# A change to a kernel

A Trainium2 kernel in Tile. Each change is traced through the code before it is run; then its result is given, and at the end why.

## The inputs

From the reference program:

~~~python
D_MODEL = 1024
BATCH = 1
SEQ = 512
DEPTH = 1
D_INNER = 2 * D_MODEL
D_ATTN = D_INNER // 2
D_SSM = D_INNER - D_ATTN
SB_HEAD_DIM = 64
SB_HEADS = D_ATTN // SB_HEAD_DIM
SSM_HEAD_DIM = 64
SSM_HEADS = D_SSM // SSM_HEAD_DIM
SSM_GROUPS = 2
SSM_STATE = 128
CONV_WIDTH = 4
SSD_CHUNK = 128
Q_BLOCK = 128
NORM_EPS = 1e-6
D_XBC = D_SSM + 2 * SSM_GROUPS * SSM_STATE
D_PROJ = 4 * D_ATTN + D_XBC + SSM_HEADS + D_SSM
DT_MIN = 1e-3
DT_MAX = 1e-1
DEPTH_2 = 2
ROPE_THETA = 500000.0
D_FF = 4 * D_MODEL
N_EVEN = (DEPTH_2 + 1) // 2
N_ODD = DEPTH_2 // 2
A_HEADS = 8
A_HEAD_DIM = 64
A_WIDTH = A_HEADS * A_HEAD_DIM
A_ROT_DIM = A_HEAD_DIM // 4
IDX_HEADS = 16
IDX_DIM = 64
TOPK_MAX = 256
B_GROUPS = 8
B_GROUP_DIM = 64
B_WIDTH = B_GROUPS * B_GROUP_DIM
CONV_WIDTH_2 = 3
EVEN_COLS = (A_WIDTH, A_WIDTH, A_WIDTH,
             IDX_HEADS * IDX_DIM, IDX_DIM, IDX_HEADS,
             B_WIDTH, B_WIDTH, B_WIDTH)
EVEN_IN_WIDTH = sum(EVEN_COLS)
EVEN_OUT_WIDTH = A_WIDTH + B_WIDTH
def setup_inputs(seed=0):
    out = dict(first_inputs(seed))
    for name, value in second_inputs(seed + 1).items():
        if name != "x":
            out[name + "_2"] = value
    return out
def setup_inputs(seed=0):
    import zlib
    import numpy as np
    out = dict(_drawn_inputs(seed))
    spreads = {}
    factors = {'conv_b': 4.149,
     'norm_mix_post_2': 3.173,
     'norm_ffn_pre_2': 3.345,
     'norm_ffn_post_2': 3.465,
     'odd_q_norm_2': 8.0,
     'odd_kv_norm_2': 4.819}
    for name, (base, spread) in spreads.items():
        noise = np.random.default_rng([zlib.crc32(name.encode()), seed]).standard_normal(out[name].shape)
        drawn = base * np.exp(spread * noise) if base else spread * noise
        out[name] = jnp.asarray(drawn.astype(out[name].dtype))
    for name, factor in factors.items():
        out[name] = (out[name] * factor).astype(out[name].dtype)
    return out
~~~

## The kernel

This version passes the check below. Parts that the changes do not touch are left out, as marked.

~~~python
import math
from contextlib import ExitStack
import numpy as np
import concourse.bass as bass
import concourse.tile as tile
from concourse import mybir
from concourse.masks import make_identity
F32 = mybir.dt.float32
F32R = mybir.dt.float32r
BF16 = mybir.dt.bfloat16
I32 = mybir.dt.int32
AF = mybir.ActivationFunctionType
ALU = mybir.AluOpType
PSUM = bass.MemoryType.PSUM
P = 128
S = 512
NT = S // P
D = 1024
KD = D // P
EPS = 1e-6
NEG = -1e30
HUGE = -3e38
MAGIC = 12582912.0
SILU_SET = "silu_and_others"
EXP_SET = "natural_log_exp_and_others"
WPRIO = 1
FEED0 = 2
RATE1 = 2
RATE2 = 1
RATE3 = 1
ND = 4
def bcast(ap, dims):
    return bass.AP(ap.tensor, ap.offset, [list(ap.ap[0])] + [list(d) for d in dims])
class Net:
    def __init__(self, ctx, tc, A, out, dbg=None, stop=None):
        self.ctx, self.tc, self.nc, self.A, self.out = ctx, tc, tc.nc, A, out
        self.dbg = dbg or {}
        self.stop = stop
        self.n = 0
        self.table = None
        self.table_users = []
        self.queue = []
        self.c = ctx.enter_context(tc.tile_pool(name="consts", bufs=1))
        self.w = ctx.enter_context(tc.tile_pool(name="weights", bufs=1))
        self.x = ctx.enter_context(tc.tile_pool(name="resid", bufs=KD))
        self.l = ctx.enter_context(tc.tile_pool(name="long", bufs=16))
        self.hp = ctx.enter_context(tc.tile_pool(name="operand", bufs=1))
        self.dr = ctx.enter_context(tc.tile_pool(name="dram", bufs=1, space=bass.MemoryType.DRAM))
        self.xT_dram = self.dr.tile([KD, P, S], F32, name="xT_dram")
        self.r = ctx.enter_context(tc.tile_pool(name="rinv", bufs=3))
        self.psd = ctx.enter_context(tc.tile_pool(name="psd", bufs=ND, space=PSUM))
        self.psa = ctx.enter_context(tc.tile_pool(name="psa", bufs=8 - ND, space=PSUM))
    def nm(self, s):
        self.n += 1
        return f"{s}_{self.n}"
    def t(self, pool, tag, shape=(P, S), dt=F32, **kw):
        return pool.tile(list(shape), dt, name=self.nm(tag), tag=tag, **kw)
    def bank(self, which="a"):
        return self.t(self.psa if which == "a" else self.psd, "ps" + which)
    def dump(self, name, ap, idx=None):
        if name in self.dbg:
            dst = self.dbg[name]
            self.nc.gpsimd.dma_start(dst if idx is None else dst[idx], ap)
    def use_table(self, name):
        i = self.nc.scalar.preload_act_table_set(name)
        for u in self.table_users:
            self.order(i, u)
        self.table, self.table_users = i, []
    def order(self, later, earlier):
        self.tc.add_manual_dep(
            later.ins,
            earlier.ins.name,
            mybir.DependencyInfo(mybir.DependencyClass.NoSync, mybir.DependencyReason.DATA),
            reason="table order",
        )
    def act(self, out, in_, func, **kw):
        i = self.nc.scalar.activation(out, in_, func, **kw)
        self.order(i, self.table)
        self.table_users.append(i)
        return i
    def wsplit(self, raw):
        n = 1
        for d in raw.shape[1:]:
            n *= d
        hi = self.w.tile([P, 1024], F32R, name=self.nm("whi"), tag="whi", bufs=3)[:, :n]
        lo = self.w.tile([P, 1024], F32R, name=self.nm("wlo"), tag="wlo", bufs=3)[:, :n]
        h, l = hi, lo
        if len(raw.shape) == 3:
            h, l = (a.rearrange("p (a b) -> p a b", a=raw.shape[1]) for a in (hi, lo))
        elif len(raw.shape) == 4:
            h, l = (a.rearrange("p (a b c) -> p a b c", a=raw.shape[1], b=raw.shape[2]) for a in (hi, lo))
        with self.tc.high_priority(WPRIO):
            self.split(raw, h, l)
        return hi, lo
    def wload(self, k0, kc, pieces):
        raw = self.w.tile([P, 2048], F32, name=self.nm("raw"), tag="raw", bufs=2)
        cw = sum(n for _, _, n in pieces)
        raw = raw[:, : kc * cw].rearrange("p (k f) -> p k f", k=kc)
        at = 0
        for src, c, n in pieces:
            with self.tc.high_priority(WPRIO):
                self.nc.sync.dma_start(
                    raw[:, :, at : at + n], src[k0 * P : (k0 + kc) * P, c : c + n].rearrange("(k p) f -> p k f", p=P)
                )
            at += n
        return raw
    def wtiles(self, src, k0, kc, c0, width):
        for u in range(c0, c0 + width, 256):
            cw = min(256, c0 + width - u)
            raw = self.wload(k0, kc, [(src, u, cw)])
            for m in range(0, cw, P):
                mw = min(P, cw - m)
                hi, lo = self.wsplit(raw[:, :, m : m + mw])
                h3, l3 = (a.rearrange("p (k f) -> p k f", k=kc) for a in (hi, lo))
                yield u + m - c0, mw, h3, l3
    def mm3(self, ps, wh, wl, rh, rl, first, last):
        mm = self.nc.tensor.matmul
        mm(ps, wh, rh, start=first, stop=False)
        mm(ps, wh, rl, start=False, stop=False)
        mm(ps, wl, rh, start=False, stop=last)
    def dense(self, *args, **kw):
        for _ in self.gdense(*args, **kw):
            pass
    def dense_tok(self, *args, **kw):
        for _ in self.gdense_tok(*args, **kw):
            pass
    def gdense(self, src, c0, width, rhs, cb, k0=0, order=None):
        kc = len(rhs)
        for col, mw, hi, lo in self.wtiles(src, k0, kc, c0, width):
            ps = self.bank("d")
            for n, k in enumerate(order or range(kc)):
                self.mm3(ps[:mw], hi[:, k, :], lo[:, k, :], rhs[k][0], rhs[k][1], n == 0, n == kc - 1)
                if n % 2:
                    yield
            cb(ps, col, mw)
        yield
    def feed(self, n=1):
        while n > 0 and self.queue:
            try:
                next(self.queue[0])
                n -= 1
            except StopIteration:
                self.queue.pop(0)
    def drain(self, n=0):
        while len(self.queue) > n:
            self.feed()
    def gdense_tok(self, src, c0, width, lhs, cb, cols=512, step=2, more=None):
        kc = len(lhs)
        src1, c1, w1 = more or (None, 0, 0)
        first = width
        width += w1
        for u in range(0, width, cols):
            cw = min(cols, width - u)
            banks = [self.bank("d" if i < ND else "a") for i in range(NT)]
            for ka in range(0, kc, 2 * step):
                kb = min(2 * step, kc - ka)
                pieces = [(src, c0 + u, max(0, min(cw, first - u)))]
                if u + cw > first:
                    pieces.append((src1, c1, u + cw - first))
                raw = self.wload(ka, kb, pieces)
                for kk in range(0, kb, step):
                    kn = min(step, kb - kk)
                    hi, lo = self.wsplit(raw[:, kk : kk + kn, :])
                    for i in range(NT):
                        for k in range(kn):
                            kg = ka + kk + k
                            lh, ll = lhs[kg]
                            sl = slice(i * P, (i + 1) * P)
                            ws = slice(k * cw, (k + 1) * cw)
                            o = banks[i][:, :cw]
                            mm = self.nc.tensor.matmul
                            mm(o, lh[:, sl], hi[:, ws], start=kg == 0, stop=False)
                            mm(o, lh[:, sl], lo[:, ws], start=False, stop=False)
                            mm(o, ll[:, sl], hi[:, ws], start=False, stop=kg == kc - 1)
                        if kg == kc - 1:
                            cb(banks[i], i, u, cw)
                        yield
        yield
    def split(self, src, hi, lo, scale=None):
        nc = self.nc
        if scale is None:
            nc.scalar.copy(hi, src)
            nc.vector.tensor_tensor(lo, src, hi.bitcast(F32), ALU.subtract)
        else:
            nc.scalar.activation(hi, src, AF.Copy, scale=scale)
            nc.vector.scalar_tensor_tensor(lo, src, scale, hi.bitcast(F32), ALU.mult, ALU.subtract)
    def pair(self, pool, tag):
        n = {"bufs": 10} if tag == "cqkv" else {}
        return self.t(pool, tag, dt=F32R, **n), self.t(pool, tag, dt=F32R, **n)
    def operand(self, k):
        tag, n = ("ha", 10) if k < 5 else ("hb", 6)
        return self.t(self.hp, tag, dt=F32R, bufs=n), self.t(self.hp, tag, dt=F32R, bufs=n)
    def rsqrt_bc(self, acc, width, out=None):
        ps = self.bank("a")
        self.nc.tensor.matmul(ps, self.ones, acc, start=True, stop=True)
        return self.rsqrt(ps, 1.0 / width)
    def rsqrt(self, ssq, scale):
        nc = self.nc
        ms = self.t(self.r, "ra", bufs=1)
        nc.vector.tensor_scalar(ms, ssq, scale, EPS, ALU.mult, ALU.add)
        y = self.t(self.r, "rr", bufs=2)
        self.rsqrt_of(y, ms)
        return y
    def rsqrt_of(self, y, ms):
        nc = self.nc
        self.act(y, ms, AF.Ln)
        self.act(y, y, AF.Exp, scale=-0.5)
        nc.vector.tensor_tensor(ms, ms, y, ALU.mult)
        nc.vector.scalar_tensor_tensor(ms, ms, -0.5, y, ALU.mult, ALU.mult)
        nc.vector.scalar_tensor_tensor(y, ms, 1.5, y, ALU.add, ALU.mult)
    def square_acc(self, acc, src, first, tmp_pool):
        if first:
            self.nc.scalar.activation(acc, src, AF.Square)
        else:
            q = self.t(tmp_pool, "sq", bufs=1)
            self.nc.scalar.activation(q, src, AF.Square)
            self.nc.vector.tensor_tensor(acc, acc, q, ALU.add)
    def constants(self, tmp):
        nc, A, c = self.nc, self.A, self.c
        self.ident = self.t(c, "ident", (P, P))
# ... lines 221 to 229 left out
        def tri(tag, value, other, base, sgn, dt):
            f = self.t(tmp, "trif", (P, P), bufs=2)
            nc.gpsimd.memset(f, value)
            nc.gpsimd.affine_select(
                out=f, in_=f, compare_op=ALU.is_ge, fill=other, base=base, pattern=[[-sgn, P]], channel_multiplier=sgn
            )
            if dt is F32:
                m = self.t(c, tag, (P, P))
            else:
                m = self.t(c, tag, (P, P), dt)
            nc.vector.tensor_copy(m, f)
            return m
# ... lines 242 to 245 left out
        def rows(items):
            n = sum(k for _, _, k in items)
            r = self.t(tmp, "rows", (P, P), bufs=2)
            col = self.t(c, self.nm("cols"), (P, n))
            at, where = 0, {}
            for name, src, k in items:
                nc.scalar.dma_start(r[at : at + k, :], src)
                where[name] = col[:, at : at + k]
                at += k
            return r, col, n, where
        def vec(a):
            return a.rearrange("o (k p) -> (o k) p", p=P)
# ... lines 258 to 294 left out
    def rope_tables(self):
        nc, c = self.nc, self.c
        NF = 24
        with self.tc.tile_pool(name="rope", bufs=1) as p:
# ... lines 299 to 316 left out
            for i in range(2):
                b = self.t(p, "pb", sh, BF16)
                nc.gpsimd.tensor_copy(b, rest)
                f = self.t(p, f"pc{i}", sh)
                nc.gpsimd.tensor_copy(f, b)
                nrest = self.t(p, f"pr{i}", sh)
                nc.gpsimd.tensor_tensor(nrest, rest, f, ALU.subtract)
                pieces.append(f)
                rest = nrest
# ... lines 326 to 340 left out
            def frac(x):
                nc.gpsimd.tensor_scalar(t2, x, MAGIC, -MAGIC, ALU.add, ALU.add)
                nc.gpsimd.tensor_tensor(x, x, t2, ALU.subtract)
            first = True
            for j in range(4):
# ... lines 346 to 362 left out
    def rope_finish(self):
        for t in (self.sin, self.cos):
            before = self.table_users[-1]
            self.order(self.act(t, t, AF.Sin, scale=6.283185), before)
    def start(self):
        nc, A = self.nc, self.A
        x2 = A["x"].rearrange("o (i p) d -> p (o i) d", p=P)
        w_ada = A["w_ada"].rearrange("o k f -> (o k) f")
        with self.tc.tile_pool(name="start", bufs=1) as p:
            xt = self.t(p, "xt", (P, NT, D))
            for i in range(NT):
                nc.sync.dma_start(xt[:, i, :], x2[:, i, :])
            self.constants(p)
            col = self.col
            ca = self.t(self.c, "cact", (P, 8))
            self.use_table(SILU_SET)
            self.act(ca, col["c"], AF.Silu)
            acc = self.t(p, "acc", (P, 2048))
            for k in range(KD):
                wk = self.t(p, "wada", (P, 2048), bufs=4)
                nc.sync.dma_start(wk, w_ada[k * P : (k + 1) * P, 0:2048])
                if k == 0:
                    nc.vector.tensor_scalar(acc, wk, ca[:, 0:1], None, ALU.mult)
                else:
                    nc.vector.scalar_tensor_tensor(acc, wk, ca[:, k : k + 1], acc, ALU.mult, ALU.add)
            ss = self.t(p, "ss", (P, NT))
            junk = self.t(p, "junk", (P, D))
            for i in range(NT):
                nc.scalar.activation(junk, xt[:, i, :], AF.Square, accum_out=ss[:, i : i + 1])
            ms = self.t(p, "ms", (P, NT))
            nc.vector.tensor_scalar(ms, ss, 1.0 / D, EPS, ALU.mult, ALU.add)
            half = self.t(p, "half", (P, NT))
            nc.gpsimd.memset(half, -0.5)
            y = self.t(p, "y", (P, NT))
            nc.gpsimd.tensor_tensor(y, ms, half, ALU.pow)
            nc.vector.tensor_tensor(ms, ms, y, ALU.mult)
            nc.vector.scalar_tensor_tensor(ms, ms, -0.5, y, ALU.mult, ALU.mult)
            nc.vector.scalar_tensor_tensor(y, ms, 1.5, y, ALU.add, ALU.mult)
            self.xT = []
            for k in range(KD):
                ps = self.bank("a")
                for i in range(NT):
                    nc.tensor.transpose(ps[:, i * P : (i + 1) * P], xt[:, i, k * P : (k + 1) * P], self.ident)
                xk = self.t(self.x, "xT")
                nc.scalar.copy(xk, ps)
                self.xT.append(xk)
            for i in range(NT):
                nc.vector.tensor_scalar(xt[:, i, :], xt[:, i, :], y[:, i : i + 1], None, ALU.mult)
            xn = []
            for k in range(KD):
                ps = self.bank("a")
                for i in range(NT):
                    nc.tensor.transpose(ps[:, i * P : (i + 1) * P], xt[:, i, k * P : (k + 1) * P], self.ident)
                xk = self.t(self.l, "L")
                nc.scalar.copy(xk, ps)
                xn.append(xk)
            pm = self.bank("d")
            for j in range(16):
                nc.tensor.matmul(pm[:, j : j + 1], acc[:, j * P : (j + 1) * P], self.ones[:, 0:1], start=True, stop=True)
            shift = self.t(self.c, "shift", (P, 8))
            gs = self.t(self.c, "gs", (P, 8))
            nc.vector.tensor_tensor(shift, pm[:, 0:8], col["b_ada"][:, 0:8], ALU.add)
            nc.vector.tensor_tensor(gs, pm[:, 8:16], col["b_ada"][:, 8:16], ALU.add)
            nc.vector.scalar_tensor_tensor(gs, gs, 1.0, col["g_in"], ALU.add, ALU.mult)
            self.ca = ca
            h = []
            for k in range(KD):
                hi, lo = self.operand(k)
                nc.scalar.activation(hi, xn[k], AF.Identity, scale=gs[:, k : k + 1], bias=shift[:, k : k + 1])
                nc.vector.tensor_scalar(xn[k], xn[k], gs[:, k : k + 1], shift[:, k : k + 1], ALU.mult, ALU.add)
                nc.vector.tensor_tensor(lo, xn[k], hi.bitcast(F32), ALU.subtract)
                self.dump("h", xn[k], k)
                h.append((hi, lo))
        return h
    def gate(self, p):
        nc, A = self.nc, self.A
        w_ada = A["w_ada"].rearrange("o k f -> (o k) f")
        acc = [self.t(p, "tmp", bufs=4) for _ in range(2)]
        for k in range(0, KD, 2):
            raw = self.w.tile([P, 2048], F32, name=self.nm("raw"), tag="raw", bufs=2)
            nc.sync.dma_start(
                raw.rearrange("p (k f) -> p k f", k=2),
                w_ada[k * P : (k + 2) * P, 2048:3072].rearrange("(k p) f -> p k f", p=P),
            )
            for kk in range(2):
                for q in range(2):
                    wk = raw[:, kk * D + q * 512 : kk * D + q * 512 + 512]
                    cc = self.ca[:, k + kk : k + kk + 1]
                    if k + kk == 0:
                        nc.vector.tensor_scalar(acc[q], wk, cc, None, ALU.mult)
                    else:
                        nc.vector.scalar_tensor_tensor(acc[q], wk, cc, acc[q], ALU.mult, ALU.add)
        pm = self.bank("a")
        for j in range(8):
            nc.tensor.matmul(
                pm[:, j : j + 1], acc[j // 4][:, (j % 4) * P : (j % 4 + 1) * P], self.ones[:, 0:1], start=True, stop=True
            )
        self.gatec = self.t(self.c, "gate", (P, 8))
        nc.vector.tensor_tensor(self.gatec, pm[:, 0:8], self.col["b_ada"][:, 16:24], ALU.add)
    def block1(self):
        nc, A, col, tc = self.nc, self.A, self.col, self.tc
        w_in = A["w_in"].rearrange("o k f -> (o k) f")
        with tc.tile_pool(name="ssd", bufs=1) as p:
            zs, za = [], []
            self.rope_tables()
            def cb_zs(ps, c, mw):
                z = self.t(self.l, "L")
                self.act(z, ps, AF.Silu)
                zs.append(z)
            for j in range(KD):
                nc.sync.dma_start(self.xT_dram[j], self.xT[j])
            v = [[self.t(self.x, "xT") for _ in range(2)] for _ in range(NT)]
            dtt = self.t(self.c, "dtt", (P, NT, 16))
            def take_v(i, at, src):
                end = at + src.shape[1]
                while at < end:
                    n = min(end, (at // 512 + 1) * 512) - at
                    nc.scalar.copy(v[i][at // 512][:, at % 512 : at % 512 + n], src[:, :n])
                    src = src[:, n:] if at + n < end else None
                    at += n
            def cb_dt(ps, i, c, cw):
                take_v(i, 0, ps[:, : cw - 16])
                nc.vector.tensor_copy(dtt[:, i, :], ps[:, cw - 16 : cw])
            def cb_v(ps, i, c, cw):
                take_v(i, 332 + c, ps[:, :cw])
            def cb_za(ps, c, mw):
                z = self.t(self.l, "L")
                nc.scalar.copy(z, ps)
                za.append(z)
            self.dense(w_in, 5648, 1024, self.h, cb_zs)
            self.dense_tok(w_in, 2048, 332, self.h, cb_dt, cols=348, more=(w_in, 5632, 16))
            xbc = [None] * 12
            cw, cbias = col["conv_w"], col["conv_b"]
            def take_x(j, ps):
                u = self.t(p, "cu", (P, S + 3), bufs=2)
                nc.vector.memset(u[:, 0:3], 0.0)
                nc.scalar.copy(u[:, 3:], ps)
                t = self.t(p, "tmp", bufs=4)
                nc.vector.tensor_scalar(t, u[:, 0:S], cw[:, j : j + 1], None, ALU.mult)
                for q in range(1, 4):
                    nc.vector.scalar_tensor_tensor(
                        t, u[:, q : q + S], cw[:, q * 12 + j : q * 12 + j + 1], t, ALU.mult, ALU.add
                    )
                o = self.t(p, "xbc", bufs=12)
                self.act(o, t, AF.Silu, bias=cbias[:, j : j + 1])
                self.dump("xbc", o, j)
                xbc[j] = o
            self.dense(w_in, 4096 + D, 512, self.h, lambda ps, c, mw: take_x(8 + c // P, ps))
            self.dense(w_in, 4096, D, self.h, lambda ps, c, mw: take_x(c // P, ps))
            self.rope_finish()
            self.use_table(EXP_SET)
            self.queue.append(self.gdense_tok(w_in, 2048 + 332, 692, self.h, cb_v, cols=346))
            self.queue.append(self.gdense(w_in, 3072, D, self.h, cb_za))
            ys, acc = self.ssd(p, xbc, dtt, zs)
            self.gate(p)
        rs = self.rsqrt_bc(acc, D)
        for j in range(8):
            nc.vector.scalar_tensor_tensor(ys[j], ys[j], col["g_ssm"][:, j : j + 1], rs, ALU.mult, ALU.mult)
            self.dump("y_ssm", ys[j], j)
        if self.stop == "ssd":
            return
        w_out = A["w_out"].rearrange("o k f -> (o k) f")
        with tc.tile_pool(name="o", bufs=8) as po:
            with tc.tile_pool(name="stick", bufs=1) as p:
                acc = self.t(self.r, "acc", bufs=2)
                os = []
                self.stick(p, po, w_in, v, acc, os, za)
            if self.stop == "stick":
                return
            hs, part = [], []
            for j in range(8):
                hi, lo = self.operand(j)
                self.split(ys[j], hi, lo)
                hs.append((hi, lo))
            def cb_p(ps, c, mw):
                t = self.t(self.l, "L")
                nc.scalar.copy(t, ps)
                part.append(t)
            self.dense(w_out, 0, D, hs, cb_p, k0=8)
            with tc.tile_pool(name="ya", bufs=16) as p:
                self.out1(p, os, acc, za, part)
    def ssd(self, p, xbc, dtt, zs):
        nc = self.nc
        ps = self.tr_tile([dtt[:, i, :] for i in range(NT)], 16)
        dt = self.t(p, "dt", (16, S), bufs=1)
        nc.vector.tensor_scalar(dt, ps[:16], self.dtb, None, ALU.add)
        u = self.t(p, "tmp", (16, S), bufs=4)
        self.act(u, dt, AF.Abs)
        self.act(u, u, AF.Exp, scale=-1.0)
        self.act(u, u, AF.Ln, bias=1.0)
        nc.vector.scalar_tensor_tensor(dt, dt, 0.0, u, ALU.max, ALU.add)
        na = self.t(self.c, "na", (16, 1))
        self.act(na, self.alog, AF.Exp)
        nc.vector.tensor_scalar(u, dt, na, -1.0, ALU.mult, ALU.mult)
        acum = self.t(p, "acum", (16, S), bufs=1)
        keep = self.t(p, "tmp", (16, S), bufs=4)
        nc.gpsimd.memset(keep, 1.0)
        for i in range(NT):
            nc.gpsimd.memset(keep[:, i * P : i * P + 1], 0.0)
        nc.vector.tensor_tensor_scan(acum, keep, u, 0.0, ALU.mult, ALU.add)
        ahl = self.t(p, "ahl", (48, S), F32R, bufs=1)
        nc.vector.tensor_copy(ahl, bcast(self.zero48[:, 0:1], [(0, S)]))
        self.split(acum, ahl[0:16], ahl[32:48])
        dtT = self.t(self.c, "dtT", (P, NT, 16))
        acT = self.t(self.c, "acT", (P, NT, 16))
        ps = self.bank("a")
        for i in range(NT):
            nc.tensor.transpose(ps[:, i * 16 : i * 16 + 16], dt[:, i * P : (i + 1) * P], self.ident[:16, :16])
            nc.tensor.transpose(ps[:, 64 + i * 16 : 80 + i * 16], acum[:, i * P : (i + 1) * P], self.ident[:16, :16])
        nc.vector.tensor_copy(dtT, ps[:, 0:64].rearrange("p (i h) -> p i h", i=NT))
        nc.vector.tensor_copy(acT, ps[:, 64:128].rearrange("p (i h) -> p i h", i=NT))
        ex = self.t(p, "ex", (16, 4, 16), bufs=1)
        end = acum[:, P - 1 :: P]
        nc.vector.tensor_tensor(
            ex,
            bcast(self.ident[:16, :16], [(0, 4), (1, 16)]),
            bcast(end, [(P, 4), (0, 16)]),
            ALU.mult,
        )
        pe = self.bank("a")
        nc.tensor.matmul(pe[:, 0:64], self.ones[:16, :], ex.rearrange("h c g -> h (c g)"), start=True, stop=True)
        dec = self.t(self.c, "dec", (P, NT, 16))
        dte = self.t(self.c, "dte", (P, NT, 16))
        pe3 = pe[:, 0:64].rearrange("p (c g) -> p c g", c=NT)
        nc.vector.tensor_tensor(dte, pe3, acT, ALU.subtract)
        self.act(dte, dte, AF.Exp)
        self.act(dec, pe3, AF.Exp)
        ys = []
        acc = self.t(self.r, "acc", bufs=2)
        first = True
        for g in range(2):
            bT, cT = xbc[8 + g], xbc[10 + g]
            xd = [self.t(p, "xd", bufs=NT) for _ in range(NT)]
            for c in range(NT):
                ps = self.bank("a")
                for j in range(4):
                    nc.tensor.transpose(ps[:, j * P : (j + 1) * P], xbc[g * 4 + j][:, c * P : (c + 1) * P], self.ident)
                nc.vector.tensor_tensor(
                    xd[c].rearrange("p (h d) -> p h d", h=8),
                    ps.rearrange("p (h d) -> p h d", h=8),
                    bcast(dtT[:, c, g * 8 : g * 8 + 8], [(1, 8), (0, 64)]),
                    ALU.mult,
                )
                self.feed(FEED0)
            ps = self.bank("a")
            for c in range(NT):
                nc.tensor.transpose(ps[:, c * P : (c + 1) * P], bT[:, c * P : (c + 1) * P], self.ident)
            bt = self.t(p, "bt", bufs=1)
            nc.scalar.copy(bt, ps)
            ps = self.bank("a")
            for c in range(NT):
                sl = slice(c * P, (c + 1) * P)
                nc.tensor.matmul(ps[:, sl], bT[:, sl], cT[:, sl], start=True, stop=True)
            gm = self.t(p, "gm", bufs=1)
            nc.vector.tensor_tensor(
                gm.rearrange("p (c l) -> p c l", c=NT),
                ps.rearrange("p (c l) -> p c l", c=NT),
                bcast(self.tri01, [(0, NT), (1, P)]),
                ALU.mult,
            )
            prev = []
            for c in range(NT - 1):
                xe = self.t(p, "tmp", bufs=4)
                nc.vector.tensor_tensor(
                    xe.rearrange("p (h d) -> p h d", h=8),
                    xd[c].rearrange("p (h d) -> p h d", h=8),
                    bcast(dte[:, c, g * 8 : g * 8 + 8], [(1, 8), (0, 64)]),
                    ALU.mult,
                )
                ps = self.bank("a")
                nc.tensor.matmul(ps, bt[:, c * P : (c + 1) * P], xe, start=True, stop=True)
                st = self.t(p, "st", bufs=3)
                if c == 0:
                    nc.scalar.copy(st, ps)
                else:
                    nc.vector.tensor_tensor(
                        st.rearrange("p (h d) -> p h d", h=8),
                        prev[-1].rearrange("p (h d) -> p h d", h=8),
                        bcast(dec[:, c, g * 8 : g * 8 + 8], [(1, 8), (0, 64)]),
                        ALU.mult,
                    )
                    nc.vector.tensor_tensor(st, st, ps, ALU.add)
                prev.append(st)
                self.feed(FEED0)
            for jj in range(4):
                j = g * 4 + jj
                ms = []
                e = self.t(p, "tmp", bufs=4)
                for h in (2 * j, 2 * j + 1):
                    half = slice((h % 2) * 64, (h % 2) * 64 + 64)
                    pb = self.bank("a")
                    sel = bcast(self.sel48[:, h : h + 1], [(0, P)])
                    nc.tensor.matmul(pb, sel, ahl, start=True, stop=True)
                    m = self.t(p, "tmp", bufs=4)
                    for c in range(NT):
                        sl = slice(c * P, (c + 1) * P)
                        nc.vector.tensor_scalar(
                            m[:, sl], pb[:, sl], acT[:, c, h : h + 1], 0.0, ALU.subtract, ALU.min
                        )
                    self.act(e[half, P:], pb[half, P:], AF.Exp)
                    self.act(m, m, AF.Exp)
                    nc.vector.tensor_tensor(m, m, gm, ALU.mult)
                    ms.append(m)
                    self.feed(FEED0)
                pd = self.bank("a")
                for c in range(NT):
                    sl = slice(c * P, (c + 1) * P)
                    for q in range(2):
                        nc.tensor.matmul(
                            pd[q * 64 : q * 64 + 64, sl],
                            xd[c][:, jj * P + q * 64 : jj * P + q * 64 + 64],
                            ms[q][:, sl],
                            start=True,
                            stop=True,
                        )
                po = self.bank("a")
                for c in range(1, NT):
                    sl = slice(c * P, (c + 1) * P)
                    nc.tensor.matmul(po[:, sl], prev[c - 1][:, jj * P : (jj + 1) * P], cT[:, sl], start=True, stop=True)
                nc.vector.tensor_tensor(e[:, P:], e[:, P:], po[:, P:], ALU.mult)
                x = xbc[j]
                nc.vector.scalar_tensor_tensor(x, x, self.dsk[:, j : j + 1], pd, ALU.mult, ALU.add)
                nc.vector.tensor_tensor(x[:, P:], x[:, P:], e[:, P:], ALU.add)
                self.dump("y", x, j)
                y = zs[j]
                nc.vector.tensor_tensor(y, x, y, ALU.mult)
                self.square_acc(acc, y, first, p)
                first = False
                ys.append(y)
                self.feed(FEED0)
        return ys, acc
    def stacks(self, p, ps, tag, both, scale, nk=6, nq=3):
        nc = self.nc
        res = []
        for q in range(2):
            src = ps[q * 64 : q * 64 + 64]
            outs = []
            for order in ((0, 64), (64, 0))[: 2 if both else 1]:
                s = self.t(p, tag, dt=F32R, bufs=nq if tag == "qs" else nk)
                hi, lo = s[order[0] : order[0] + 64], s[order[1] : order[1] + 64]
                if scale is None:
                    nc.scalar.copy(hi, src)
                    nc.vector.tensor_tensor(lo, src, hi.bitcast(F32), ALU.subtract)
                else:
                    nc.scalar.activation(hi, src, AF.Copy, scale=scale)
                    nc.vector.scalar_tensor_tensor(lo, src, scale, hi.bitcast(F32), ALU.mult, ALU.subtract)
                outs.append(s)
            res.append(outs)
        return res
    UNITS = [[(0, 3, 0)], [(1, 3, 0)], [(0, 0, 0), (0, 2, P)], [(1, 0, 0), (1, 2, P)], [(0, 1, 0), (1, 1, 256)]]
    GROUPS = ((0,), (1, 3), (2,))
    def attend(self, pairs, scores, vals, out, wt_tile, rate):
        nc = self.nc
        prev = None
        for n in range(len(pairs) + 1):
            cur = {}
            gen = scores(pairs[n], cur) if n < len(pairs) else iter(())
            if prev is not None:
                po = None
                todo = [(g, q) for g in self.GROUPS for q in range(2)]
            wT = [[None] * NT, [None] * NT]
            for s in range(7):
                next(gen, None)
                self.feed(rate)
                if prev is None:
                    continue
                if s < 6:
                    g, q = todo[s]
                    ps = self.bank("a")
                    off, at = 0, {}
                    for j in g:
                        at[j] = off
                        for i in range(j, NT):
                            nc.tensor.transpose(
                                ps[:, off + (i - j) * P : off + (i - j + 1) * P],
                                prev[(q, i)][:, j * P : (j + 1) * P],
                                self.ident,
                            )
                        off += (NT - j) * P
                    t = wt_tile()
                    if q == 0:
                        nc.vector.tensor_copy(t[:, :off], ps[:, :off])
                    else:
                        nc.scalar.copy(t[:, :off], ps[:, :off])
                    for j in g:
                        wT[q][j] = t[:, at[j] : at[j] + (NT - j) * P]
                if s in (2, 4, 6):
                    if po is None:
                        po = self.bank("a")
                    for j in self.GROUPS[s // 2 - 1]:
                        for q in range(2):
                            nc.tensor.matmul(
                                po[q * 64 : q * 64 + 64, j * P :],
                                vals(pairs[n - 1], q, j),
                                wT[q][j],
                                start=j == 0,
                                stop=j == 2,
                            )
            for _ in gen:
                pass
            if prev is not None:
                out(pairs[n - 1], po)
            prev = cur
    def stick(self, p, po_pool, w_in, v, acc, os, za):
        nc = self.nc
        st = {}
        def take(j, which, ps):
            if which == 0:
                st[(j, 0)] = self.stacks(p, ps, "qs", False, 0.125)
            else:
                st[(j, 1)] = self.stacks(p, ps, "ks", True, None)
        def qk(u):
            for which in range(2):
                yield from self.gdense(
                    w_in, which * D + u * 256, 256, self.h, lambda ps, c, mw: take(2 * u + c // P, which, ps)
                )
        for u in range(4):
            self.queue.append(qk(u))
        def scores(j, wt):
            while (j, 1) not in st:
                self.feed()
            if j == 6:
                self.use_table(SILU_SET)
                for z in za:
                    self.act(z, z, AF.Silu)
                self.use_table(EXP_SET)
            qs, ks = st[(j, 0)], st[(j, 1)]
            for unit in self.UNITS:
                ps = self.bank("a")
                used = 0
                for q, i, off in unit:
                    w = (i + 1) * P
                    o = ps[:, off : off + w]
                    lh = qs[q][0][:, i * P : (i + 1) * P]
                    nc.tensor.matmul(o, lh, ks[q][0][:, :w], start=True, stop=False)
                    nc.tensor.matmul(o, lh, ks[q][1][:, :w], start=False, stop=False)
                    nc.tensor.matmul(ps[:, off + i * P : off + w], self.identb, self.mask_strict, start=False, stop=True)
                    used = off + w
                a = self.t(p, "sa", bufs=2)
                d = self.t(p, "sd", bufs=10)
                self.act(a[:, :used], ps[:, :used], AF.Abs)
                self.act(a[:, :used], a[:, :used], AF.Exp, scale=-1.0)
                self.act(a[:, :used], a[:, :used], AF.Ln, bias=1.0)
                nc.vector.scalar_tensor_tensor(a[:, :used], ps[:, :used], 0.0, a[:, :used], ALU.max, ALU.add)
                for q, i, off in unit:
                    w = (i + 1) * P
                    src = a[:, off : off + w]
                    dst = d[:, off : off + w]
                    nc.vector.tensor_tensor_scan(
                        dst[:, ::-1], bcast(self.ones[:, 0:1], [(0, w)]), src[:, ::-1], 0.0, ALU.mult, ALU.add
                    )
                    wt[(q, i)] = dst
                nc.vector.tensor_tensor(d[:, :used], ps[:, :used], d[:, :used], ALU.subtract)
                self.act(d[:, :used], d[:, :used], AF.Exp)
                yield
        def vals(j, q, s):
            return v[s][j // 4][:, (j % 4) * P + q * 64 : (j % 4) * P + q * 64 + 64]
        def out(j, po):
            o = self.t(po_pool, "o")
            nc.scalar.copy(o, po)
            self.dump("o", o, j)
            self.square_acc(acc, o, j == 0, p)
            os.append(o)
        self.attend(list(range(8)), scores, vals, out, lambda: self.t(p, "wT", bufs=5), RATE1)
        self.drain()
    def out1(self, p, os, acc, za, part):
        nc, col = self.nc, self.col
        w_out = self.A["w_out"].rearrange("o k f -> (o k) f")
        ra = self.rsqrt_bc(acc, D)
        ha = []
        for j in range(8):
            o = os[j]
            nc.vector.scalar_tensor_tensor(o, o, col["g_sb"][:, j : j + 1], ra, ALU.mult, ALU.mult)
            nc.vector.tensor_tensor(o, o, za[j], ALU.mult)
            self.dump("y_attn", o, j)
            hi, lo = self.pair(p, "ya")
            self.split(o, hi, lo)
            ha.append((hi, lo))
        self.xT = []
        for j in range(KD):
            x = self.t(self.x, "xT")
            nc.sync.dma_start(x, self.xT_dram[j])
            self.xT.append(x)
        gf, gp = col["g_f"], col["mix_pre"]
        gfp = self.t(self.c, "gfp", (P, 8))
        nc.vector.tensor_tensor(gfp, gf, gp[:, 0:8], ALU.mult)
        gf2 = self.t(self.c, "gf2", (P, 8))
        nc.vector.tensor_tensor(gf2, gf, gf, ALU.mult)
        acc1 = self.t(self.r, "acc", bufs=2)
        acc2 = self.t(self.r, "acc", bufs=2)
        hn = []
        def cb(ps, c, mw):
            j = c // P
            x = self.xT[j]
            nc.vector.tensor_tensor(part[j], part[j], ps, ALU.add)
            nc.vector.scalar_tensor_tensor(x, part[j], self.gatec[:, j : j + 1], x, ALU.mult, ALU.add)
            self.dump("x1", x, j)
            hi, lo = self.operand(j)
            self.split(x, hi, lo, gfp[:, j : j + 1])
            hn.append((hi, lo))
# ... lines 863 to 883 left out
    def tok_cols(self, bc):
        ps = self.bank("a")
        for i in range(NT):
            self.nc.tensor.matmul(
                ps[:, i : i + 1], bc[0:1, i * P : (i + 1) * P], self.ones[0:1, 0:1], start=True, stop=True
            )
        t = self.t(self.c, "tokc", (P, NT), bufs=3)
        self.nc.vector.tensor_copy(t, ps[:, :NT])
        return t
    def rope(self, p, x, heads, i, f0, half):
        nc = self.nc
        a, b = x[:, :, 0:half], x[:, :, half : 2 * half]
        cs = bcast(self.cos[:, i, f0 : f0 + half], [(0, heads), (1, half)])
        sn = bcast(self.sin[:, i, f0 : f0 + half], [(0, heads), (1, half)])
        ts = []
        for u, v in ((a, cs), (b, sn), (b, cs), (a, sn)):
# ... lines 900 to 902 left out
            ts.append(t3)
        nc.vector.tensor_tensor(a, ts[0], ts[1], ALU.subtract)
        nc.vector.tensor_tensor(b, ts[2], ts[3], ALU.add)
    def tr_tile(self, srcs, rows):
        ps = self.bank("a")
        for i in range(NT):
            self.nc.tensor.transpose(ps[:rows, i * P : (i + 1) * P], srcs[i], self.ident)
        return ps
# ... lines 911 to 924 left out
    def dsa(self, p):
# ... lines 926 to 931 left out
        with tc.tile_pool(name="idx", bufs=1) as pi:
            pidx = [self.t(pi, "pidx", (P, 1104), bufs=NT) for _ in range(NT)]
            def cb_i(ps, i, c, cw):
                nc.scalar.activation(pidx[i][:, c : c + cw], ps[:, :cw], AF.Copy, scale=rt[:, i : i + 1])
# ... lines 936 to 941 left out
            for a, b in ((0, 64), (64, 0)):
                s = self.t(self.l, "L", dt=F32R)
                nc.scalar.copy(s[a : a + 64], ps[0:64])
                nc.vector.tensor_tensor(s[b : b + 64], ps[0:64], s[a : a + 64].bitcast(F32), ALU.subtract)
                kst.append(s)
            score = [None] + [self.t(self.l, "L") for _ in range(3)]
# ... lines 948 to 974 left out
        def cb_qk(ps, i, c, cw):
            nc.scalar.activation(pqk[i][:, c : c + cw], ps[:, :cw], AF.Copy, scale=rt[:, i : i + 1])
# ... lines 977 to 980 left out
        def cb_v(ps, i, c, cw):
            nc.scalar.activation(vt[i], ps, AF.Copy, scale=rt[:, i : i + 1])
# ... lines 983 to 986 left out
        def cb_gc(ps, c, mw):
            t = self.t(p, "cgc", bufs=2)
            nc.vector.tensor_tensor(t, ps, rn, ALU.mult)
            gcs[c // P] = t
        def cb_xi(ps, c, mw):
            j = self.cj
            u = self.t(p, "cu2", (P, S + 2), bufs=1)
            nc.vector.memset(u[:, 0:2], 0.0)
            nc.vector.tensor_tensor(u[:, 2:], ps, rn, ALU.mult)
            nc.vector.tensor_tensor(u[:, 2:], u[:, 2:], gcs[0], ALU.mult)
            y = self.t(p, "cy", bufs=1)
            nc.vector.tensor_scalar(y, u[:, 0:S], cw[:, j : j + 1], None, ALU.mult)
            for q in range(1, 3):
                nc.vector.scalar_tensor_tensor(y, u[:, q : q + S], cw[:, q * 4 + j : q * 4 + j + 1], y, ALU.mult, ALU.add)
            ys[0] = y
        def cb_gb(ps, c, mw):
            j = self.cj
            y = ys[0]
            nc.vector.tensor_tensor(y, y, rn, ALU.mult)
            nc.vector.tensor_tensor(y, y, ps, ALU.mult)
            self.dump("conv2", y, j)
            hi, lo = self.pair(self.l, "L")
            self.split(y, hi, lo)
            cat[4 + j] = (hi, lo)
# ... lines 1011 to 1023 left out
        with tc.tile_pool(name="datt", bufs=1) as pa:
# ... lines 1025 to 1040 left out
            def out(j, po):
                hi, lo = self.pair(self.l, "L")
                self.split(po, hi, lo)
                cat[j] = (hi, lo)
# ... lines 1045 to 1054 left out
    def mla(self, p):
# ... lines 1056 to 1063 left out
        with tc.tile_pool(name="compress", bufs=1) as pc:
            ct = [self.t(pc, "ct", (P, 672), bufs=NT) for _ in range(NT)]
            def cb_c(ps, i, c, cw):
                nc.scalar.activation(ct[i][:, c : c + cw], ps[:, :cw], AF.Copy, scale=rt[:, i : i + 1])
# ... lines 1068 to 1097 left out
        for i in range(NT):
            for c in range(2):
                ps = self.bank("d")
                for k in range(2):
                    sl, ws = slice(i * P, (i + 1) * P), slice(c * 512, c * 512 + 512)
                    (lh, ll), (wh, wl) = ckv[k], wv[k]
                    nc.tensor.matmul(ps, lh[:, sl], wh[:, ws], start=k == 0, stop=False)
                    nc.tensor.matmul(ps, lh[:, sl], wl[:, ws], start=False, stop=False)
                    nc.tensor.matmul(ps, ll[:, sl], wh[:, ws], start=False, stop=k == 1)
                t = self.t(p, "vt", bufs=8)
                nc.scalar.copy(t, ps)
# ... lines 1109 to 1111 left out
        with tc.tile_pool(name="heads", bufs=1) as p:
            qts, kfs = {}, {}
            def prepare(u):
                qt = [self.t(p, "qt", (P, 384), bufs=2 * NT) for _ in range(NT)]
                def cb_q(ps, i, c, cw):
                    nc.scalar.activation(qt[i], ps[:, :cw], AF.Copy, scale=rqk[:, 0, i : i + 1])
                yield from self.gdense_tok(two(A["odd_w_uq_2"]), u * 384, 384, cq, cb_q)
                for i in range(NT):
                    self.rope(p, qt[i].rearrange("p (h d) -> p h d", h=4)[:, :, 64:96], 4, i, 8, 16)
                for j in (2 * u, 2 * u + 1):
                    qts[j] = qt
            for u in range(4):
                self.queue.append(prepare(u))
            def scores(j, wt):
# ... lines 1126 to 1130 left out
                for k in range(2):
                    ws = slice(k * P, (k + 1) * P)
                    self.mm3(pk, hi[:, ws], lo[:, ws], ckv[k][0], ckv[k][1], k == 0, k == 1)
                qf, kf = [], []
# ... lines 1135 to 1157 left out
            def out(j, po):
                hi, lo = self.pair(self.l, "L")
                self.split(po, hi, lo)
                res.append((hi, lo))
# ... lines 1162 to 1173 left out
        acc = self.t(self.r, "acc", bufs=2)
        m = [None] * KD
        def take(src, j, own=False):
            self.square_acc(acc, src, j == 0, p)
            t = src if own else self.t(p, "mix", bufs=KD)
            nc.scalar.activation(t, src, AF.Copy, scale=gain[:, j : j + 1])
            m[j] = t
# ... lines 1181 to 1201 left out
        acc = [None] * KD
        for f in range(4):
            h1 = []
            def cb1(ps, c, mw):
                a = self.t(p, "ma", bufs=2)
                nc.vector.scalar_tensor_tensor(a, ps, 0.0, rn, ALU.max, ALU.mult)
                nc.scalar.activation(a, a, AF.Square)
                hi, lo = self.pair2(p)
                self.split(a, hi, lo)
                h1.append((hi, lo))
            self.dense(w1, f * 1024, 1024, hn, cb1)
            def cb2(ps, c, mw):
                j = c // P
                if f == 0:
                    acc[j] = self.t(p, "macc", bufs=KD)
                    nc.scalar.copy(acc[j], ps)
                else:
                    nc.vector.tensor_tensor(acc[j], acc[j], ps, ALU.add)
                if f == 3:
                    take(acc[j], j, True)
            self.dense(w2, 0, D, h1, cb2, k0=f * 8)
    def pair2(self, p):
        return (self.t(self.l, "L", dt=F32R), self.t(p, "h1", dt=F32R, bufs=16))
    def block2(self):
        nc, tc, A, col = self.nc, self.tc, self.A, self.col
        for layer in range(2):
            ly = slice(layer * 8, layer * 8 + 8)
            with tc.tile_pool(name="mixer", bufs=1) as p:
                parts = self.dsa(p) if layer == 0 else self.mla(p)
            with tc.tile_pool(name="post", bufs=1) as p:
                take, finish = self.post(p, col["mix_post"][:, ly], col["ffn_pre"][:, ly], f"xm{layer}")
                def cb(ps, c, mw):
                    take(ps, c // P)
# ... lines 1235 to 1243 left out
            with tc.tile_pool(name="mlp", bufs=1) as p:
# ... lines 1245 to 1247 left out
        with tc.tile_pool(name="end", bufs=2) as p:
# ... lines 1249 to 1258 left out
    def build(self):
        self.h = self.start()
        self.block1()
        if self.stop in ("ssd", "stick", "out1"):
            return
        self.block2()
_INS = [
# ... lines 1266 to 1270 left out
def hybrid_kernel(tc, aps, out, dbg=None, stop=None):
    with ExitStack() as ctx:
        Net(ctx, tc, aps, out, dbg, stop).build()
def kernel(**inputs):
# ... lines 1275 to 1278 left out
    for name in _INS:
        a = np.ascontiguousarray(inputs[name])
        arrays[f"in_{name}"] = a
        aps[name] = nc.dram_tensor(f"in_{name}", a.shape, mybir.dt.from_np(a.dtype), kind="ExternalInput").ap()
    out = nc.dram_tensor("out_0", (1, S, D), F32, kind="ExternalOutput").ap()
# ... lines 1284 to 1288 left out
~~~

## The check

Each version is built for the chip and then run in the instruction-level simulator with its race detector on. The run must end, and the outputs must be finite and agree with the reference within bounds. A version can fail by a data race, a semaphore race, a deadlock, NaN or inf, wrong values, a read of memory that it has not written, or a refusal by the build. The simulator fills memory that was never written with NaN and refuses most reads of bytes that still belong to an earlier tile. Tile gives a tile its slot at its first write; tiles of one tag take their slots in the order in which the code first writes them, while other ready work may be reordered; a deadlock over slots is found when the kernel is built.

## Change 1, to the kernel above

~~~diff
--- before.py
+++ after.py
@@ -25,6 +25,7 @@
 EXP_SET = "natural_log_exp_and_others"
 WPRIO = 1
 FEED0 = 2
+GATE = 3
 RATE1 = 2
 RATE2 = 1
 RATE3 = 1
@@ -434,10 +435,9 @@
                 self.dump("h", xn[k], k)
                 h.append((hi, lo))
         return h
-    def gate(self, p):
+    def gate(self, acc):
         nc, A = self.nc, self.A
         w_ada = A["w_ada"].rearrange("o k f -> (o k) f")
-        acc = [self.t(p, "tmp", bufs=4) for _ in range(2)]
         for k in range(0, KD, 2):
             raw = self.w.tile([P, 2048], F32, name=self.nm("raw"), tag="raw", bufs=2)
             nc.sync.dma_start(
@@ -452,6 +452,9 @@
                         nc.vector.tensor_scalar(acc[q], wk, cc, None, ALU.mult)
                     else:
                         nc.vector.scalar_tensor_tensor(acc[q], wk, cc, acc[q], ALU.mult, ALU.add)
+        self.gacc = acc
+    def gate_columns(self):
+        nc, acc = self.nc, self.gacc
         pm = self.bank("a")
         for j in range(8):
             nc.tensor.matmul(
@@ -514,7 +517,6 @@
             self.queue.append(self.gdense_tok(w_in, 2048 + 332, 692, self.h, cb_v, cols=346))
             self.queue.append(self.gdense(w_in, 3072, D, self.h, cb_za))
             ys, acc = self.ssd(p, xbc, dtt, zs)
-            self.gate(p)
         rs = self.rsqrt_bc(acc, D)
         for j in range(8):
             nc.vector.scalar_tensor_tensor(ys[j], ys[j], col["g_ssm"][:, j : j + 1], rs, ALU.mult, ALU.mult)
@@ -654,14 +656,15 @@
                     sel = bcast(self.sel48[:, h : h + 1], [(0, P)])
                     nc.tensor.matmul(pb, sel, ahl, start=True, stop=True)
                     m = self.t(p, "tmp", bufs=4)
-                    for c in range(NT):
-                        sl = slice(c * P, (c + 1) * P)
-                        nc.vector.tensor_scalar(
-                            m[:, sl], pb[:, sl], acT[:, c, h : h + 1], 0.0, ALU.subtract, ALU.min
-                        )
+                    nc.vector.tensor_tensor(
+                        m.rearrange("p (c l) -> p c l", c=NT),
+                        pb.rearrange("p (c l) -> p c l", c=NT),
+                        bcast(acT[:, 0, h : h + 1], [(16, NT), (0, P)]),
+                        ALU.subtract,
+                    )
                     self.act(e[half, P:], pb[half, P:], AF.Exp)
                     self.act(m, m, AF.Exp)
-                    nc.vector.tensor_tensor(m, m, gm, ALU.mult)
+                    nc.vector.scalar_tensor_tensor(m, m, 1.0, gm, ALU.min, ALU.mult)
                     ms.append(m)
                     self.feed(FEED0)
                 pd = self.bank("a")
@@ -766,6 +769,7 @@
     def stick(self, p, po_pool, w_in, v, acc, os, za):
         nc = self.nc
         st = {}
+        gacc = [self.t(po_pool, "o") for _ in range(2)]
         def take(j, which, ps):
             if which == 0:
                 st[(j, 0)] = self.stacks(p, ps, "qs", False, 0.125)
@@ -786,6 +790,10 @@
                 for z in za:
                     self.act(z, z, AF.Silu)
                 self.use_table(EXP_SET)
+            if j == GATE:
+                self.gate(gacc)
+            if j == GATE + 2:
+                self.gate_columns()
             qs, ks = st[(j, 0)], st[(j, 1)]
             for unit in self.UNITS:
                 ps = self.bank("a")
~~~

### Trace

1. The diff, in order.
 - `GATE = 3` is a new constant.
 - `gate(self, acc)` takes its accumulators from the caller. It formerly took two tiles of the ssd tag `tmp`. It still uses tag `raw` (2 slots) four times.
 - `gate_columns` holds the eight matmuls, one `psa` bank and the write of `gatec`.
 - `block1` loses the call after `ssd`.
 - `ssd`: four `tensor_scalar` (subtract, then min with 0) become one `tensor_tensor` subtract over `[P, 4, 128]`. The clamp moves after the Exp, as min with 1.0 ahead of the multiply by `gm`.
 - `stick`: `gacc` is two tiles of tag `o` (8 slots). `gate(gacc)` is called at j = 3 and `gate_columns()` at j = 5.

2. Tag `o` now carries ten tiles. Can it lock? `out(j)` runs at the end of attend trip n = j+1. Before trip 3, o0 and o1 are written. Trip 3 starts with `gate`, which writes g0 and g1. Then come o2 (trip 3), o3 (trip 4), and `gate_columns` at the start of trip 5, followed by o4 and o5. That is o0, o1, g0, g1, o2, o3, o4, o5, which fills the 8 slots. o6 (trip 7) and o7 (trip 8) need g0 and g1 back, whose last reads are `acc[j // 4]` in trip 5. Those reads depend on no later `o` tile. With slots given at first write, the early `tile()` calls hold nothing. The ring closes.

3. Tag `raw`: a queued generator may be suspended when `gate` runs. `qk(u)` yields 9 + 9 = 18 times, 72 in all. In trip 0 `(0, 1)` appears on the 14th next, and seven `feed(2)` bring it to 28. Later trips add 14: 42, then 56 before trip 3. The position is 2 yields into `qk(3)`. Its raw has been split for m = 0 and is still to be split for m = 128, so one slot is held and one remains.
 Gate's raw tiles can pass one after another through the free slot, each freed by its vector reads. If one waited for the held slot instead, the split for m = 128 needs only that loaded raw and a `whi`/`wlo` slot of three. It does not depend on gate's sums, and ready work may be reordered. No cycle appears.

4. Does `gate_columns` read written bytes? `self.gacc` is set in trip 3 and read in trip 5. For k = 0 both `acc[q]` are fully written by `tensor_scalar`. `acc[0]` and `acc[1]` have 512 columns each, and j = 7 reads columns 384 to 511 of `acc[1]`. `self.ca` lives in `consts`. `gatec` is written before `out1` uses it. `pm` comes from `psa` at the start of a trip, before this trip's `po` exists, and is released by one vector add. This closes.

5. The broadcast operand: `acT` is `(P, NT, 16)`, so `acT[:, 0, h:h+1]` starts at element h. `[(16, 4), (0, 128)]` visits h, 16+h, 32+h and 48+h, each 128 times. For c = 3, h = 15 the element is 63, the last one. Dim 0 is kept as the partition step. One input is PSUM and one SBUF, so the limit of one PSUM tensor input that the Trainium skill gives under "PSUM — Partial Sum Buffer" holds. The output is all 512 columns of `m`.

6. `pb` is read by VectorE and then by ScalarE for `e`. Both reads are traced accesses of one bank, and Tile orders same-bank pairs of engines. There is no new collision.

7. Are the values algebraically the same? exp(min(x, 0)) equals min(exp(x), 1). On the causal side x is at most a rounding error above 0 and both forms give 1 there. On the other side `gm` is 0. A finite exponential therefore gives the same final `m`.

8. Does the exponential stay finite on the other side? `acum` is a running sum of -dt·exp(alog), restarted at each 128-column chunk by `keep`. For row s and column l with s > l in a chunk, x = acum[l] - acum[s], which is positive and grows over as many as 127 steps. Formerly `ALU.min` with 0.0 kept Exp's input at or below 0. Now Exp receives x itself. fp32 exp overflows above about 88.7, and the Trainium skill ("ScalarE: Activation LUTs") notes that exp has to deal with overflow far positive.

9. How large is x? The bound needs an average dt·A of about 0.70 over 127 steps. `DT_MAX` is 0.1, and dt is a softplus of the bias plus a projected value, which can push it higher. The draw of `alog` is not printed. If A reaches the order of 16, dt of about 0.044 is enough. One entry of one head in one chunk suffices among 16 heads and 4 chunks. Overflow is thus plausible, even likely, but not proved by printed lines.

10. Does an inf survive? `scalar_tensor_tensor(m, m, 1.0, gm, ALU.min, ALU.mult)` takes min(inf, 1) = 1 first, then 1·0 = 0. No NaN arises from inf·0, and outputs would stay correct. The inf exists, though, as the written output of `self.act(m, m, AF.Exp)`, and the check can fail on an inf on the way. The old order of clamp and Exp excluded it.

11. Space: `o` keeps 8 slots, `tmp` keeps 4, and `gatec` keeps its shape and pool. No growth. Removing `gate` from `ssd` removes no wait that anything else uses.

12. Weighing: slot order, raw reuse, broadcast and name flow all close. The one open risk is the unclamped Exp in `ssd`, met before any stick code. If large anti-causal differences occur and intermediates are held to be finite, the run stops there with inf. If either condition fails, the version passes, since min before the multiply repairs the value. The forecast is a narrow one for inf on the way.

Verdict before the run: it produces NaN or inf (chance of passing: 46 in 100).

### Result

The version produced NaN or inf.

~~~text
NonfiniteError: dt.float32@tmp_340_1874_set:[[512, 128], [1, 512]]_acted has 2679 nonfinite elements, 4.08782958984375%
~~~

## Trying a fix

Steps 8 to 10 found this: `tmp_340` has the shape of `m`, 128 partitions by 512 columns, and its 2679 nonfinite elements (4.0878 percent of 65536) fit anti-causal overflow at `self.act(m, m, AF.Exp)`. The clamp must precede Exp; one whole-tile `min` keeps the merged subtract.

~~~diff
--- before.py
+++ after.py
@@ -663,7 +663,8 @@
                         ALU.subtract,
                     )
+                    nc.vector.tensor_scalar(m, m, 0.0, None, ALU.min)
                     self.act(e[half, P:], pb[half, P:], AF.Exp)
                     self.act(m, m, AF.Exp)
-                    nc.vector.scalar_tensor_tensor(m, m, 1.0, gm, ALU.min, ALU.mult)
+                    nc.vector.tensor_tensor(m, m, gm, ALU.mult)
                     ms.append(m)
                     self.feed(FEED0)
~~~

Exp again receives at most 0 for every element of `m`, so it cannot overflow, and the product with `gm` has its old values. The clamp works in place on a fully written tile and takes no slot. The remaining risk is what the first stop hid: the ten `o` tiles, the two `raw` slots shared with `qk`, and the moved gate. The trace counted these through without a cycle, so a pass is likely. Chance of passing: 86 in 100.

The patched version passed the check.

The run confirms that clamping `m` before Exp cures the overflow, and that the gate move and its `o` and `raw` use pass; nothing was run on a chip. The patch keeps the merged subtract and gives up folding the clamp into the multiply. Restoring `tensor_tensor` was not tested alone. The older chunk loop, with `ALU.min` in its `tensor_scalar`, is another place for the clamp.

## Why change 1 failed

The rule comes from the message: an inf in the output of an Exp fails, even if a later instruction would remove it. Before the change, `ALU.min` with 0.0 in the same `tensor_scalar` as the subtract protected Exp. By the code's arithmetic a chip would likely give the right values from the failing version; this is not run, and neither a large finite `exp` input nor VectorE's min on inf is settled here.

The trace in hindsight. The forecast was right. Step 8 decided it by noting that Exp had lost its clamp at 0, and step 10 placed the inf at the output of `self.act(m, m, AF.Exp)`. Steps 8 and 10 hold. Recounted: 9 + 9 = 18 yields per `qk`, 72 in all, position 56 before trip 3, 88.7 / 127 ≈ 0.70, and last `acT` element 48 + 15 = 63.

Step 9 rested on the unprinted draw of `alog`; the result settles that the differences are large enough. It also settles step 10's doubt whether an inf on the way is refused. Step 7 took the mask's zeros from `tri01`, whose building call is left out. The patched version keeps the gate move and its two `o` tiles, so the slot doubts of steps 2 and 3 close. A deadlock over slots is found when the kernel is built, and the failing version had already been built and run as far as this Exp, so its stop did not hide such a deadlock, as the text before the fix's run supposed.

To carry over. When a clamp is moved from before an Exp to after it, bound the Exp's raw input over the masked entries too: equal final values do not help if the check refuses an inf in the intermediate tile.
